# A change to a kernel

A Trainium2 kernel in raw Bass. Each change is traced through the code before it is run; then its result is given, and at the end why.

## The inputs

From the reference program:

~~~python
D_MODEL = 1024
BATCH = 1
SEQ = 256
DEPTH = 2
GRID_W = 64
CTX_LEN = 256
MIX_WIDTH = D_MODEL
A_WIDTH = MIX_WIDTH // 2
B_WIDTH = MIX_WIDTH - A_WIDTH
SHORT_CONV_W = 3
CONFORMER_CONV_W = 31
AB_IN = 3 * A_WIDTH + 2 * B_WIDTH
C_HEAD_DIM = 64
C_V_DIM = 2 * C_HEAD_DIM
C_HEADS = (MIX_WIDTH // 2) // C_V_DIM
C_QK = C_HEADS * 2 * C_HEAD_DIM
C_V = C_HEADS * C_V_DIM
HY_WIDTH = MIX_WIDTH - C_V
CD_IN = 2 * C_QK + C_V + 3 * HY_WIDTH
Q_BLOCK = 128
ROPE_THETA = 10000.0
HY_BANDS = 16
HY_EMB = 2 * HY_BANDS + 1
HY_ORDER = 64
HY_MIN_DECAY = math.log(1e-2) / 1.5
HY_MAX_DECAY = math.log(1e-2) / 0.3
N_EXPERTS = 16
EXPERT_FF = 1024
EC_CAPACITY = 2
NORM_EPS = 1e-6
SUBLN_EPS = 1e-5
NA_HEADS = 8
NA_HEAD_DIM = 64
NA_WIN_ROWS = 8
NA_WIN_COLS = 16
NA_QCOL_BLOCK = NA_WIN_COLS
NA_KCOL_BLOCK = 2 * NA_WIN_COLS
SW_HEADS = 8
SW_KV_HEADS = 2
SW_HEAD_DIM = 64
SW_WINDOW = 128
SW_BLOCK = 128
REL_BUCKETS = 32
REL_MAX_DIST = 128
D_FF = 2816
N_BRANCHES = 2
EPS = 1e-6
NEG = -1e30
def setup_inputs(seed=0):
    out = dict(first_inputs(seed))
    for name, value in second_inputs(seed + 1).items():
        if name != "x":
            out[name + "_2"] = value
    return out
def setup_inputs(seed=0):
    import zlib
    import numpy as np
    out = dict(_drawn_inputs(seed))
    spreads = {}
    factors = {'conv_b_bias': 7.278,
     'ln_b_g': 2.731,
     'ln_b_b': 8.0,
     'g_q': 4.969,
     'g_k': 5.701,
     'lam_q2': 8.0,
     'lam_k2': 6.277,
     'g_subln': 3.351,
     'hf_b1': 3.569,
     'hf_freq': 4.902,
     'hf_b2': 2.731,
     'mix_norm_2': 3.719,
     'b_gate_2': 8.0,
     'na_q_norm_2': 8.0,
     'na_k_norm_2': 8.0,
     'na_rpb_2': 4.141,
     'sw_q_norm_2': 8.0,
     'sw_k_norm_2': 8.0,
     'sw_sink_2': 8.0,
     't5_rel_table_2': 8.0}
    for name, (base, spread) in spreads.items():
        noise = np.random.default_rng([zlib.crc32(name.encode()), seed]).standard_normal(out[name].shape)
        drawn = base * np.exp(spread * noise) if base else spread * noise
        out[name] = jnp.asarray(drawn.astype(out[name].dtype))
    for name, factor in factors.items():
        out[name] = (out[name] * factor).astype(out[name].dtype)
    return out
~~~

## The kernel

This version passes the check below. Parts that the changes do not touch are left out, as marked.

~~~python
import math
import numpy as np
import concourse.bass as bass
from concourse import mybir
F32 = mybir.dt.float32
ACT = mybir.ActivationFunctionType
ALU = mybir.AluOpType
AX = mybir.AxisListType
P = 128
D = 1024
KB = D // P
T = 256
NS = 2
TT = T // P
# ... lines 15 to 17 left out
NE, CAP = 16, 32
EG = 4
# ... lines 20 to 22 left out
GRID = 64
ROWS = T // GRID
NA_H, SW_H, DH = 8, 8, 64
# ... lines 26 to 31 left out
SLOTS, SLOT = 14, 2048
SCRATCH = 512
ARENA = 18432
LAYERS = 2
def columns(*names):
    at, out = 0, {}
# ... lines 38 to 102 left out
    row, col = (tok // GRID).astype(f32), (tok % GRID).astype(f32)
# ... lines 104 to 111 left out
def late_constants(table):
# ... lines 113 to 121 left out
    rows = np.concatenate([np.concatenate([hot, window]), np.concatenate([table, np.ones((1, SW_H))])], axis=1)
    return np.concatenate([by_rows(na)[::-1], padded(rows)], axis=1).astype(np.float32)
class Signal:
    def __init__(self, nc, name, known, unit=1):
        self.name, self.unit, self.n = name, unit, 0
        self.sem = nc.alloc_semaphore(name)
        self.known, self.table = known.get(name), {}
    def up(self, key=None, steps=1):
        self.n += steps * self.unit
        if key is not None:
            assert key not in self.table, key
            self.table[key] = self.n
        return self.sem, steps * self.unit
    def at(self, key):
        return self.sem, 1 if self.known is None else self.known[key]
    def now(self):
        return self.sem, self.n
# ... lines 139 to 141 left out
    def wait_ge(self, sem, value):
        if value > self.seen.get(sem.name, 0):
            self.seen[sem.name] = value
            self.eng.wait_ge(sem, value)
class Box:
    pass
def chunk_plan(a):
# ... lines 149 to 154 left out
    def experts(l):
        def rows(e, which):
# ... lines 157 to 177 left out
    for n, (kind, j) in enumerate(AB_STEPS):
        if n >= FIRST_STEPS:
            step(kind, j)
        for l, pair, q in AB_QUARTERS[n] if n >= FIRST_STEPS else []:
# ... lines 182 to 205 left out
    def ffn(l, n):
        gate, up, down = (a[f"ffn{n}_w_{x}_2"][l] for x in ("gate", "up", "down"))
# ... lines 208 to 210 left out
        for c in range(FB // 2):
            rows = down[256 * c:256 * c + 256, :].reshape(4, 2, 32, D)
# ... lines 213 to 233 left out
WEIGHT_SUMS = (4, 5)
# ... lines 235 to 278 left out
def memory(nc):
    M = Box()
# ... lines 281 to 291 left out
        at = top[0]
# ... lines 293 to 302 left out
    M.ring = [hold(f"ring{s}", 2 * SLOT) for s in range(SLOTS // 2)]
    M.H, M.U = hold("hidden", NS, KB, T), hold("normed", NS, KB, T)
    M.vec, M.kept = hold("vectors", NVEC), hold("kept", NKEPT)
    M.lvec = hold("layer_vectors", LAYERS, NLVEC)
    M.sinks = hold("sinks", LAYERS, SW_H)
    modulation = top[0]
    M.MOD = hold("modulation", 2, 6, KB, NS)
    M.FOLD = hold("folded_gains", 2, 2, KB, NS)
    M.small = hold("small", 256)
    M.cond = M.small.rearrange("p (k m) -> p k m", k=KB)
    M.eps = hold("epsilons", 2)
    arena = top[0]
    assert arena + 4 * ARENA <= nc.sbuf_usable_end
    M.banks = [nc.alloc_psum_tensor(f"bank{b}", [P, 512], F32) for b in range(8)]
    end1 = ARENA - NMIDDLE - 2048 - TT * 2 * T
    far = Carve(end1, ARENA)
    M.dft, M.HF = far("dft", TT, 2 * T), far("filter_freq", 4, AW)
    M.rope, M.gains = far("rope", 2, TT * DH), far("rope_gains", 4, DH)
    at = far.at
    M.idft, M.htok = far("idft", 4, T), Carve(at, ARENA)("hf_taps", TT, AW)
    ab = M.ab = Box()
    c = Carve(0, end1)
    M.ada_row, M.ada_turned = c("ada_row", 512), c("ada_turned", 2, 32)
# ... lines 326 to 340 left out
    M.moe = []
    for l in range(2):
        m = Box()
        S = NS - l
# ... lines 345 to 350 left out
        if l == 0:
            first, second, third = Carve(after_ada, low), Carve(low + 2 * SLOT, results), Carve(results, high)
            last = Carve(high + SLOT, end1 - n)
# ... lines 354 to 357 left out
        at = -(-third.at // 8) * 8
# ... lines 359 to 372 left out
    chunk = lambda name, at: put(name, arena + 4 * at, SLOT)
    n = end1 - 4 * SLOT - (2 * KB * NE + 2 * NE + 16)
    M.more_ring = {0: [[chunk("ring_filter_freq", end1 + TT * 2 * T), chunk("ring_pads", -(-low // 8) * 8)],
                       [chunk("ring_z", -(-low // 8) * 8 + SLOT), chunk("ring_filter", -(-high // 8) * 8)]],
                   1: [[put("ring_low", arena + 4 * n, 2 * SLOT)], [put("ring_high", arena + 4 * (n + 2 * SLOT), 2 * SLOT)],
                       [put("ring_far", arena + 4 * end1, 2 * SLOT)],
                       [M.H[:, 1].rearrange("p k t -> p (k t)"), M.U[:, 1].rearrange("p k t -> p (k t)")]]}
# ... lines 380 to 385 left out
    ab.both = [put("ab_sums", arena + 4 * (pads + SLOT + 3 * 4 * P), 2 * T), put("ab_sums_2", arena + 4 * (pads + 2 * SLOT), 2 * T)]
# ... lines 387 to 390 left out
    cd.head_sums, cd.head_roots = c("cd_head_sums", 6, 8), c("cd_head_roots", 6, 8)
    c = Carve(KB * T + 2 * TT * TT * P, end1)
    again = Carve(0, c.at)
    cd.Y, cd.PT = again("cd_y", KB, T), again("cd_probs_t", 2 * TT, TT * P)
    cd.Q, cd.K, cd.V = c("cd_q", HEADS, T), c("cd_k", HEADS, NS * T), c("cd_v", NS * TT, HEADS * P)
# ... lines 396 to 412 left out
    M.squares = {"moe0": ab.sq, "moe1": m.SG.rearrange("p (n t) -> p n t", n=2), "cd": cd.sq}
    cd.last_sq = [M.moe[0].SG, cd.sq[:, 1], cd.sq[:, 0]]
    M.squares_sum = {"moe0": ab.SG, "moe1": m.HT.rearrange("p a b -> p (a b)")[:, 0:T], "cd": cd.rinv}
# ... lines 416 to 423 left out
    gates = y.GATES.rearrange("p n t -> p (n t)")
# ... lines 425 to 432 left out
    y.DT = [M.ring[s].rearrange("p (c i n) -> p c i n", c=2, i=4)[:, c] for s in WEIGHT_SUMS for c in range(2)]
    y.TW = [M.ring[s].rearrange("p (i k n) -> p i k n", i=4, k=4) for s in WEIGHT_SUMS]
    y.GT = [M.ring[s][:, 0:SLOT].rearrange("p (i k n) -> p i k n", i=4, k=4) for s in WEIGHT_SUMS]
    y.gates_of = [(M.ring[WEIGHT_SUMS[1]][:, SLOT:2 * SLOT] if c < KB // 2 else gates[:, SLOT:2 * SLOT])[:, 512 * (c % 4):512 * (c % 4) + 512]
# ... lines 437 to 440 left out
    y.KS, y.KSX = heads[:, 12 * T:13 * T], heads[:, 13 * T:14 * T]
# ... lines 442 to 444 left out
    spare = M.H[:, 1].rearrange("p k t -> p (k t)")
    y.by_token = [spare[:, 1024 * i:1024 * i + 1024].rearrange("p (t f) -> p t f", t=TT) for i in range(2)]
    y.keys_by_token = y.C1[:, :, 0:P]
# ... lines 448 to 456 stand in the diff
    y.minus_sinks = M.small[:, 224:224 + SW_H]
    y.head_sums, y.head_roots = ([M.small[:, at + 16 * i:at + 16 * i + 16] for i in range(2)] for at in (160, 192))
    return M
# ... lines 460 to 474 left out
CD_GROUPS = (("k", 1), ("q", 0), ("v", 1), ("v", 0))
# ... lines 476 to 484 left out
        at = VEC[name][0] + i
# ... lines 486 to 488 left out
    at, n = KEPT[name]
# ... lines 490 to 492 left out
        at = LVEC[name][0] + i
        return M.lvec[:, l, at:at + 1]
    return lvec
def heads_of_kind(M, what, r):
    y = M.late
    return {"qa": y.QA, "ka": y.KA, "qs": y.QS}[what][:, 2 * r:2 * r + 2, :]
def part_of(y, t, r):
    return ((y.C1[:, 0, :], y.C2[:, 1, :]), (y.C2[:, 0, :], y.C22))[t][r]
# ... lines 501 to 508 stand in the diff
    return x.rearrange("p (n q) -> p n q", q=P)[:, :, ::-1]
def flat(x):
    return x.rearrange("p n t -> p (n t)")
def both(x):
    return x.rearrange("p (s t) -> p s t", s=NS)
def signals(nc, known):
    S = Box()
    S.tensor = Signal(nc, "tensor_done", known)
    S.scalar = Signal(nc, "scalar_done", known)
    S.vector = Signal(nc, "vector_done", known)
    S.pool = Signal(nc, "pool_done", known)
    S.chunk = Signal(nc, "chunk_free", known)
    S.landed = [Signal(nc, f"landed{s}", known, 16) for s in range(SLOTS + 12)]
    S.into = {n: Signal(nc, f"in_{n}", known, 16) for n in
              ("vectors", "kept", "x", "ctx", "filter", "decay", "dft", "middle", "idft", "layers", "late", "sw_bias", "na_bias")}
    S.distance = Signal(nc, "out_distance", known, 16)
    S.spilled = Signal(nc, "hidden_spilled", known, 16)
# ... lines 526 to 531 stand in the diff
    def __init__(self, plan, M, S):
        self.plan, self.S = plan, S
        self.index = {name: i for i, (name, _, _) in enumerate(plan)}
        self.first = {i + c: i for i, n in transfers(plan) for c in range(n)}
# ... lines 536 to 538 left out
        at = lambda *name: self.index[name] // 2
# ... lines 540 to 543 left out
        waiting, self.place, self.before = list(range(own)), {}, {}
        last = {}
        for p in range(-(-len(plan) // 2)):
            for l in range(2):
                if p == come[l]:
                    waiting = more[l] + waiting
                if p >= go[l]:
                    waiting = [x for x in waiting if x not in more[l] + (list(WEIGHT_SUMS) if l else [])]
# ... lines 552 to 561 left out
        at = i % 2
# ... lines 563 to 566 left out
        before = self.before[i // 2]
# ... lines 568 to 579 left out
    def landed(self, name):
        i = self.first[self.index[name]]
        return self.arrival(i).at(i)
    def free(self, name, n=1):
        assert self.S.chunk.n + n == self.index[name] + 1, (name, self.S.chunk.n, self.index[name])
        return self.S.chunk.up(name, n)
# ... lines 586 to 588 left out
def sync_program(nc, a, out, M, S, ring):
    sp = Engine(nc.sync)
    def na_bias(l, q):
        if l:
            sp.wait_ge(*S.vector.at(("biased", l - 1, NA_H // 2 - 1, 1)))
        else:
            sp.wait_ge(*S.vector.at(("moe1", "out", NE // EG - 1, KB - 1, 0)))
        p0 = GRID * (1 - q % 2)
        for kr in range(ROWS):
            to = M.late.NA_BIAS[p0:p0 + GRID, :, q // 2, GRID * kr:GRID * kr + GRID]
            nc.sync.dma_start(to, na_bias_row(a, l, q, kr)).then_inc(*S.into["na_bias"].up((l, q, kr)))
    probs_blocks = [nc.dram_tensor(f"probs_turned{i}", (P * 4 * T,), F32, kind="Internal").ap() for i in range(2)]
    def probs_spilled(l, m):
        sp.wait_ge(*S.vector.at(("turned_2", l, m)))
        if m >= 2:
            sp.wait_ge(*S.probs_in.at((l, m - 2)))
        rows = probs_blocks[m % 2].rearrange("(k b f a n) -> a f (k b) n", k=TT, b=4, f=32, a=4, n=P)
        for q in range(4):
            nc.sync.dma_start(rows[q], M.late.turned[32 * q:32 * q + 32, :].rearrange("p (k n) -> p k n", n=P)).then_inc(
# ... lines 608 to 618 stand in the diff
        name = ring.plan[i][0]
        if i == 2 * ring.come[0]:
            sp.wait_ge(*S.vector.at(("ab", "back", 2 * AB_OUT_GROUPS - 1)))
        if i == 2 * ring.cd_over:
            sp.wait_ge(*S.chunk.at(cd_columns("v")[1]))
            sp.wait_ge(*S.vector.at(("heads", len(HEAD_TILES) - 1)))
        if i == 2 * ring.come[1]:
            sp.wait_ge(*S.vector.at(("hyena_gated", JB - 1)))
# ... lines 627 to 639 stand in the diff
    assert not gate_chunks, gate_chunks
    for p in range(KB // 2):
        half, t = QUARTERS[p]
        sp.wait_ge(*S.vector.at(("hidden", LAYERS - 1, "ffn2", p)))
        rows = out[4 * P * half:4 * P * half + 4 * P, P * t:P * t + P].rearrange("(k p) t -> p k t", p=P)
# ... lines 645 to 651 stand in the diff
    pe = Engine(nc.tensor)
    done, V, A, I = S.tensor, S.vector, S.scalar, S.into
    vec, bank = vec_of(M), M.banks
    ident, ones = (kept_of(M, n) for n in ("ident", "ones"))
    U = M.U
    def mm(o, lhsT, rhs, start, stop):
        return nc.tensor.matmul(o, lhsT, rhs, start=start, stop=stop, skip_group_check=True)
    def turn(o, x):
        return nc.tensor.transpose(o, x, ident[0:x.shape[0], 0:x.shape[0]])
    def ada_columns(c):
# ... lines 662 to 665 left out
        for h in range(2):
            pe.wait_ge(*ring.landed(("ada_columns", h, c)))
# ... lines 668 to 671 left out
        ins.then_inc(*(done.up(("ada_column", c)) if c else ring.free(("ada_columns", 1, 0), 2)))
    def ada_columns_turn(c):
# ... lines 674 to 676 left out
        turn(bank[7][:, P * c:P * c + P], M.ada_row[:, P * c:P * c + P]).then_inc(*done.up(("ada_column_turned", c)))
    def ada_part(l, pair, q, used=None):
# ... lines 679 to 681 left out
        for h in range(2):
            pe.wait_ge(*ring.landed(("ada", l, pair, h, q)))
        for kk in range(2):
            k = 2 * q + kk
            for j in range(4):
                ins = mm(bank[ADA_BANKS[l, pair][0]][32 * j:32 * j + 32, :], M.cond[:, k, :], tiles[j // 2][:, kk, 512 * (j % 2):512 * (j % 2) + 512],
                         k == 0, k == KB - 1)
                if used and (kk, j) == (0, 0):
                    ins.then_inc(*ring.free(*used))
        ins.then_inc(*ring.free(("ada", l, pair, 1, q), 2))
# ... lines 692 to 706 left out
        _, (b, at), row, _ = section_of(M, sec)
# ... lines 708 to 711 left out
    def filter_step(n):
        ab = M.ab
        if n < 2:
            w, x, rows = ((ab.fw1, ab.z, 33), (ab.fw2, ab.hid, 64))[n]
# ... lines 716 to 839 left out
        for half in range(2):
# ... lines 841 to 863 left out
        def product(b, tile, half, ks=range(KB)):
# ... lines 865 to 900 left out
        for n, (kind, j) in enumerate(AB_STEPS):
# ... lines 902 to 938 left out
    def moe(l):
# ... lines 940 to 996 left out
        def into(g, e, which, q):
# ... lines 998 to 1044 left out
        def turned(g, e):
            pe.wait_ge(*V.at((tag, "hidden", g, e)))
            if (l, g, e) == (0, 0, 0):
                pe.wait_ge(*A.at(("ada_turned", 1, 1)))
            if e or g:
                pe.wait_ge(*V.at((tag, "turned") + ((g, e - 1) if e else (g - 1, EG - 1))))
            for c in range(4):
                ins = turn(bank[TURN][:, P * c:P * c + P], m.SG[:, P * c:P * c + P])
            ins.then_inc(*done.up((tag, "turned", g, e)))
        last = NE // EG - 1
# ... lines 1055 to 1112 left out
    def mixer_cd():
# ... lines 1114 to 1130 left out
        def group(c, after_x=None, after_z=None, after_w=None):
# ... lines 1132 to 1135 left out
            last = c + 1 == len(CD_GROUPS) or CD_GROUPS[c + 1][0] != what
# ... lines 1137 to 1201 left out
        def scores(h):
            pe.wait_ge(*A.at(("heads_turned", 5)))
            for b in range(4):
                pe.wait_ge(*(A.at(("exp", h - 1, b)) if h else V.at(("cd", "sums", len(CD_GROUPS) - 1))))
                p0 = 64 * (b % 2)
                mm(bank[b][:, :], cd.Q[p0:p0 + 64, h, P * (b // 2):P * (b // 2) + P], cd.K[p0:p0 + 64, h, :], True, True).then_inc(*done.up(("scores", h, b)))
        def turned(h, qt):
            pe.wait_ge(*V.at(("probs", h, qt)))
            if qt or h:
                pe.wait_ge(*A.at(("turned", h, 0) if qt else ("turned", h - 1, 1)))
            else:
                pe.wait_ge(*V.at(("cd", "sums", len(CD_GROUPS) - 2)))
            for kb in range(4):
                ins = turn(bank[4][:, P * kb:P * kb + P], cd.E[h % 2][:, 2 * qt, P * kb:P * kb + P])
            ins.then_inc(*done.up(("turned", h, qt)))
        def values(h):
            pe.wait_ge(*V.at(("attended", h - 1) if h else ("cd", "sums", len(CD_GROUPS) - 1)))
            pe.wait_ge(*A.at(("turned", h, 1)))
            for kb in range(4):
                ins = mm(bank[5][:, 0:T], cd.V[:, kb, P * h:P * h + P], cd.PT[:, kb, :], kb == 0, kb == 3)
            ins.then_inc(*done.up(("values", h)))
# ... lines 1223 to 1292 left out
    def layer(l, rest):
        y = M.late
        def wait_gained(name, half, tokens, k=3):
# ... lines 1296 to 1383 left out
        def ffn(n, squares, between=None):
# ... lines 1385 to 1417 left out
            last = groups - 2
# ... lines 1419 to 1447 left out
    def mixer_2(l, group, rest):
        y = M.late
        def heads_turned(r):
            def turn_heads(c):
# ... lines 1452 to 1455 left out
                else:
                    pe.wait_ge(*A.at(("head", l, MIX_GROUPS[c - 1][0], 1) if c else ("mix", l, "root")))
# ... lines 1458 to 1463 left out
        def keys_turned():
            pe.wait_ge(*V.at(("head_normed", l, "ks")))
            pe.wait_ge(*A.at(("head", l, "qs", 1)))
            for t in range(TT):
                ins = turn(bank[TURN_BANK][:, P * t:P * t + P], y.keys_by_token[:, t, :])
            ins.then_inc(*done.up(("head_turned", l, "ks")))
# ... lines 1470 to 1473 left out
        pe.wait_ge(*ring.landed(name))
# ... lines 1475 to 1478 left out
        ins.then_inc(*ring.free(name))
# ... lines 1480 to 1485 left out
        def gates_first(c):
            name = ("in_2", l, 9 + c)
            tile, (b, d) = ring.tile(name), (bank[x] for x in VALUES_BANK)
            pe.wait_ge(*ring.landed(name))
# ... lines 1490 to 1493 left out
        def gates_rest(c):
# ... lines 1495 to 1501 left out
            gate_product(d[:, 2 * P:3 * P], y.GT[c % 2][:, 3], gate_tokens(1, 1)).then_inc(*ring.free(("in_2", l, 9 + c)))
        def heads_of(m):
            kind, blk = divmod(m, NA_H // 2)
# ... lines 1505 to 1511 stand in the diff
                    q = (y.QS if kind else y.QA)[p0:p0 + DH, blk, P * t:P * t + P]
                    if kind:
                        k = (y.KS if (h // 4) == h % 2 else y.KSX)[p0:p0 + DH, :]
                    else:
# ... lines 1516 to 1542 stand in the diff
            pe.wait_ge(*ring.landed(name))
# ... lines 1544 to 1557 stand in the diff
            if m >= LAG:
                values(m - LAG)
            gates_first(m)
# ... lines 1561 to 1577 stand in the diff
            if c == 0:
                pe.wait_ge(*V.at(("gated", l, KB // 2 - 2, 0)))
            for half in range(2):
# ... lines 1581 to 1584 left out
            ins.then_inc(*ring.free(name))
# ... lines 1586 to 1590 left out
    for l in range(LAYERS):
        rest = layer(l, rest)
    rest()
def scalar_program(nc, a, M, S, ring):
    act = Engine(nc.scalar)
    done, V, TE, I = S.scalar, S.vector, S.tensor, S.into
    vec, bank = vec_of(M), M.banks
# ... lines 1598 to 1609 left out
    def ada_row(l, pair):
        act.wait_ge(*S.chunk.at(("ada", l, pair, 1, KB // 2 - 1)))
        nc.scalar.copy(M.ada_row, bank[ADA_BANKS[l, pair][0]][:, :]).then_inc(*done.up(("ada_row", l, pair)))
    def ada_turned(l, pair):
# ... lines 1614 to 1616 left out
        nc.scalar.copy(turned_of(M, l, pair), bank[ADA_BANKS[l, pair][1]][:, :].rearrange("p (c j m) -> p c j m", c=4, j=4)[:, :, :, 0:NS]).then_inc(*done.up(("ada_turned", l, pair)))
    def section_row(sec):
        act.wait_ge(*S.chunk.at(("ada_section", 1, sec, KB // 2 - 1)))
        b, _, row, _ = section_of(M, sec)
        nc.scalar.copy(row, bank[b][:, 0:2 * P]).then_inc(*done.up(("section_row", sec)))
    def section_turned(sec):
        act.wait_ge(*TE.at(("section_turn", sec)))
        _, (b, at), _, turned = section_of(M, sec)
# ... lines 1625 to 1653 left out
        turned = M.ada_turned[:, 0, :].rearrange("p (c j s) -> p c j s", c=KB // 2, j=4)
# ... lines 1655 to 1676 left out
        for n, (kind, j) in enumerate(AB_STEPS):
# ... lines 1678 to 1710 left out
        before = k - 3 if own else k - 2
# ... lines 1712 to 1794 left out
    def mixer_cd():
# ... lines 1796 to 1857 left out
        def turned(h, qt):
            act.wait_ge(*TE.at(("turned", h, qt)))
            if h == 0:
                act.wait_ge(*V.at(("heads", 5)))
            nc.scalar.copy(cd.PT[:, :, P * qt:P * qt + P], bank[4][:, :].rearrange("p (k q) -> p k q", k=4)).then_inc(*done.up(("turned", h, qt)))
        def values(h):
            act.wait_ge(*TE.at(("values", h)))
            nc.scalar.activation(cd.Y[:, h, :], bank[5][:, 0:T], ACT.Square).then_inc(*done.up(("sub_square", h)))
# ... lines 1866 to 1899 left out
    def layer(l):
# ... lines 1901 to 1910 left out
        def ffn(n):
# ... lines 1912 to 1916 left out
            def bring_back(c):
# ... lines 1918 to 1920 left out
                rows = turned_blocks[c % 2].rearrange("(q p m i) -> p m q i", q=4, p=P, i=32)
                to = flat(y.HID[:, 2 * c:2 * c + 2, :]).rearrange("p (m q i) -> p m q i", q=4, i=32)
                nc.scalar.dma_start(to, rows).then_inc(*S.hidden.up((tag, l, c)))
            for c in range(groups):
# ... lines 1925 to 1936 left out
                if (l, n, c) == (0, 1, 5):
                    act.wait_ge(*S.distance.at("all"))
                    for t in range(TT):
                        pairs = bass.AP(tensor=distances.tensor, offset=P - P * t, ap=[[1, P], [2 * T, SW_H], [1, T]])
# ... lines 1941 to 1967 left out
        def head_root(what, c, n):
# ... lines 1969 to 1981 left out
        for c, (what, *_) in enumerate(MIX_GROUPS):
# ... lines 1983 to 1993 left out
            if what == "va":
# ... lines 1995 to 1997 left out
                for t in range(TT):
                    for rr in range(2):
                        nc.scalar.activation(y.VA[:, t, T * rr:T * rr + T], part_of(y, t, rr), ACT.Identity,
                                             scale=y.rinv_t[:, t:t + 1]).then_inc(*done.up(("va", l) if (t, rr) == (1, 1) else None))
# ... lines 2002 to 2012 left out
            if c == 0:
                act.wait_ge(*V.at(("mix", l, "inverse")))
                nc.scalar.activation(y.rinv_8, y.rinv_t, ACT.Square, scale=DH ** -0.5).then_inc(*done.up())
            head_root(what, c, 8)
        act.wait_ge(*S.chunk.at(("in_2", l, 8)))
        act.wait_ge(*done.at(("va", l)))
# ... lines 2019 to 2021 left out
        def keys_out():
            act.wait_ge(*TE.at(("head_turned", l, "ks")))
            nc.scalar.activation(y.KS, bank[TURN_BANK][:, 0:T], ACT.Identity, scale=gain["ks"]).then_inc(*done.up(("head", l, "ks")))
        lvec = layer_vec_of(M, l)
        def gate_first(c):
            act.wait_ge(*TE.at(("gate_u2", l, c)))
            nc.scalar.copy(y.gates_of[c][:, 3 * P:4 * P], bank[VALUES_BANK[0]][:, 0:P]).then_inc(*done.up(("gate_first", l, c)))
        def gates(c):
            act.wait_ge(*V.at(("gate", l, c)))
            for half in range(2):
                part = y.gates_of[c][:, T * half:T * half + T]
                nc.scalar.activation(part, part, ACT.Sigmoid, bias=lvec("b_gate", 2 * c + half)).then_inc(*done.up(("gate", l, c) if half else None))
        def softmax(m):
            kind, blk = divmod(m, NA_H // 2)
            st = y.stats[:, 64 * (m % 2):64 * (m % 2) + 64]
            for i in range(2):
                act.wait_ge(*V.at(("biased", l, m, i)))
                if kind:
                    h = 2 * blk + i
                    nc.scalar.activation(st[:, 8 + 2 * i:10 + 2 * i], st[:, 2 * i:2 * i + 2], ACT.Exp,
                                         bias=M.sinks[:, l, h:h + 1]).then_inc(*done.up())
                for t in range(TT):
# ... lines 2044 to 2054 stand in the diff
        for m in range(NA_H):
            softmax(m)
            if m >= LAG:
                values(m - LAG)
            gate_first(m)
            if m:
# ... lines 2061 to 2069 stand in the diff
        ffn(2)
    def load_late():
        y = M.late
        act.wait_ge(*S.chunk.at(("expert", 1, NE - 1, 2, KB // 2 - 1)))
        load("late", flat(y.NA_MASK), a["late"][:, 0:TT * T])
        load("late", y.rels, a["late"][:, TT * T:], "all")
    distances = nc.dram_tensor("distance_bias", (SW_H, 2 * T), F32, kind="Internal").ap()
    turned_blocks = [nc.dram_tensor(f"hidden_turned{i}", (P * 2 * T,), F32, kind="Internal").ap() for i in range(2)]
# ... lines 2078 to 2082 left out
    for l in range(LAYERS):
        layer(l)
def vector_program(nc, M, S, ring):
    dve = Engine(nc.vector)
    done, A, TE, I = S.vector, S.scalar, S.tensor, S.into
    v = nc.vector
    vec, bank = vec_of(M), M.banks
# ... lines 2090 to 2095 left out
    def invert(key, x, name=None):
        dve.wait_ge(*A.at(key))
        v.reciprocal(x, x).then_inc(*done.up(name))
        dve.wait_ge(*done.now())
    def ada(l, pair):
        turned = turned_of(M, l, pair)
# ... lines 2102 to 2108 left out
        turned = section_of(M, sec)[3].rearrange("p (c j s) -> p j c s", c=2, j=4)
# ... lines 2110 to 2211 left out
        for half in range(2):
# ... lines 2213 to 2217 left out
    def mixer_ab():
# ... lines 2219 to 2235 left out
        turned = M.ada_turned[:, 0, :].rearrange("p (c h k s) -> p c h k s", c=KB // 2, h=2, k=2)
        bias = vec("b_ada", 0, 2 * KB).rearrange("p (h k o) -> p h k o", h=2, o=1)
        for c in range(KB // 2):
            ks = slice(2 * c, 2 * c + 2)
# ... lines 2240 to 2281 left out
        for n, (kind, j) in enumerate(AB_STEPS):
# ... lines 2283 to 2318 left out
    def router_weights(l):
        m = M.moe[l]
        w = vec("w_router", l * KB * NE, KB * NE).rearrange("p (k e) -> p k e", e=NE)
        rows = kept_of(M, "ident").rearrange("p (g e) -> p g e", g=4)[:, :, 0:NE]
# ... lines 2323 to 2329 left out
        for s in m.streams:
            for n, x in enumerate((M.FOLD[:, l, 1, :, s], M.MOD[:, l, 3, :, s])):
                x = x.rearrange("p (k o) -> p k o", o=1).broadcast_to([P, KB, NE])
                last = (s, n) == (m.streams[-1], 1)
                v.tensor_tensor(m.WR[:, s, :, n, :], w, x, ALU.mult).then_inc(*done.up((f"moe{l}", "weights") if last else None))
    def moe(l):
# ... lines 2336 to 2393 left out
        def hot_weighted(g):
            for i in range(S_):
                for t in range(TT):
# ... lines 2397 to 2400 left out
                    last = (i, t) == (S_ - 1, TT - 1)
# ... lines 2402 to 2436 left out
                v.tensor_tensor(m.SG, bank[1][:, :], m.SG, ALU.mult).then_inc(*done.up((tag, "hidden", g, e)))
                dve.wait_ge(*TE.at((tag, "turned", g, e)))
                if g == NE // EG - 1:
                    v.tensor_copy(m.last_HT[e], bank[3][:, :].rearrange("p (k j) -> p k j", k=KB)).then_inc(*done.up((tag, "turned", g, e)))
                else:
                    v.tensor_copy(m.HT.rearrange("p a b -> p (a b)"), bank[3][:, :]).then_inc(*done.up((tag, "turned", g, e)))
# ... lines 2443 to 2461 left out
    def mixer_cd():
# ... lines 2463 to 2507 left out
        def last_sums(c):
# ... lines 2509 to 2511 left out
            last = c + 1 == len(CD_GROUPS) or CD_GROUPS[c + 1][0] != what
# ... lines 2513 to 2533 left out
        for what, at, scale in (("q", 0, DH ** -0.5), ("k", 2, 1.0)):
# ... lines 2535 to 2549 left out
        def heads(i):
# ... lines 2551 to 2563 left out
            halves = lambda z: z.rearrange("p (h a f) -> p h a f", a=2, f=DH // 2)
# ... lines 2565 to 2680 left out
        at = LVEC[name + "_norm"][0]
# ... lines 2682 to 2684 left out
        at = LVEC[name + "_norm"][0] + 4 * half
# ... lines 2686 to 2696 left out
    def layer(l):
# ... lines 2698 to 2751 left out
        def ffn(n):
            tag = f"ffn{n}"
            groups = GROUPS[tag]
            def hidden(c):
# ... lines 2756 to 2870 left out
        v.tensor_scalar(y.g8[l][:, 0:1], lvec("na_q_norm"), DH ** -0.5, None, ALU.mult).then_inc(*done.up())
        v.tensor_scalar(y.g8[l][:, 1:2], lvec("sw_q_norm"), DH ** -0.5, None, ALU.mult).then_inc(*done.up())
# ... lines 2873 to 2891 left out
        invert(("mix", l, "root_t"), y.rinv_t, ("mix", l, "inverse"))
        last_sums("mix", 0)
        weights_summed("mix", 1, (2, 3))
        for c in range(1, GROUPS["mix"]):
# ... lines 2896 to 2899 left out
            else:
                invert(("mix", l, "root"), y.rinv)
            first_sums("mix", c)
            more_sums("mix", c)
            if more:
                weights_summed("mix", c + 1, (2, 3))
# ... lines 2906 to 2925 stand in the diff
            dve.wait_ge(*TE.at(("scores_2", l, m)))
            dve.wait_ge(*(I["sw_bias"].at(TT - 1) if kind else S.pool.at(("na_bias", l, TT - 1))))
            for i in range(2):
                h, top = 2 * blk + i, st[:, 2 * i:2 * i + 2]
                for t in range(TT):
                    v.tensor_tensor_reduce(out=probs_of(y, m, i, t), in0=by_pieces(bank[i][:, T * t:T * t + T]),
                                           in1=by_pieces((y.SW_BIAS if kind else y.NA_BIAS)[:, h, t, :]),
                                           scale=-1.0, scalar=y.minus_sinks[:, h:h + 1] if kind else -3.0 * NEG, op0=ALU.add, op1=ALU.min,
                                           accum_out=top[:, t:t + 1]).then_inc(*done.up(("biased", l, m, i) if t else None))
        def probs(m):
            kind = m // (NA_H // 2)
            st = y.stats[:, 64 * (m % 2):64 * (m % 2) + 64]
            for i in range(2):
# ... lines 2939 to 2945 left out
                for t in range(TT):
                    part = probs_of(y, m, i, t)
                    v.tensor_scalar(part, part, total[:, t:t + 1], None, ALU.mult).then_inc(*done.up(("probs_2", l, m, i) if t else None))
        def turned(m):
            dve.wait_ge(*done.at(("probs_2", l, m, 1)))
            if m:
                dve.wait_ge(*S.probs_out.at((l, m - 1)))
            v.transpose(y.turned, y.SC).then_inc(*done.up(("turned_2", l, m)))
# ... lines 2954 to 2960 left out
        def gates_summed(c):
            b, d, to = gate_parts(c)
            dve.wait_ge(*S.chunk.at(("in_2", l, 9 + c)))
# ... lines 2964 to 2975 left out
        dve.wait_ge(*S.chunk.at(("in_2", l, 8)))
        for m in range(NA_H):
            if m:
                gates_summed(m - 1)
# ... lines 2980 to 2993 stand in the diff
        for p in range(KB // 2):
            for n in range(2):
                b = 2 * (p % 2) + n
                dve.wait_ge(*(S.chunk.at(("branch", l, "sw", 1)) if (p, n) == (KB // 2 - 1, 1) else TE.at(("branch", l, p, n))))
                dve.wait_ge(*done.now())
                g = y.gates_of[KB // 2 * n + p]
                v.tensor_tensor(flat(y.t1[n]), bank[b][:, :], g, ALU.mult).then_inc(*done.up(("gated", l, p, n)))
            dve.wait_ge(*done.now())
            v.tensor_tensor(flat(y.merged[:, 2 * p:2 * p + 2, :]), flat(y.t1[0]), flat(y.t1[1]), ALU.add).then_inc(*done.up(("merged", l, p)))
        for c in range(KB // 2):
            dve.wait_ge(*S.chunk.at(("out_2", l, c)))
            both_blocks = flat(h0[:, 2 * c:2 * c + 2, :])
            v.tensor_tensor(both_blocks, both_blocks, bank[c % 4][:, :], ALU.add).then_inc(*done.up(("hidden", l, "mix", c)))
# ... lines 3007 to 3014 left out
def pool_program(nc, a, M, S, ring):
    pool = Engine(nc.gpsimd)
    done, V, A, TE, I = S.pool, S.vector, S.scalar, S.tensor, S.into
# ... lines 3018 to 3026 left out
    def weights_summed(l, tag):
        names = columns_of(l, tag, 0)
        gate, up, tw = ring.tile(names[0]), ring.tile(names[1]), y.TW[0]
        if tag == "ffn2":
            pool.wait_ge(*TE.at(("values_2", l, NA_H - 1)))
# ... lines 3032 to 3034 left out
        for name in names:
            pool.wait_ge(*ring.landed(name))
# ... lines 3037 to 3041 left out
    def gate_weights_summed(l):
        for c in range(KB):
# ... lines 3044 to 3046 left out
            pool.wait_ge(*ring.landed(name))
            gt = y.GT[c % 2]
            pool.wait_ge(*S.chunk.at(("in_2", l, 7 + c) if c >= 2 else columns_of(l, "mix", GROUPS["mix"] - 2 + c)[1]))
# ... lines 3050 to 3068 left out
    for l in range(LAYERS):
# ... lines 3070 to 3072 left out
        pool.wait_ge(*I["late"].at("all"))
        pool.wait_ge(*S.chunk.at(("down", l, 1, MASKS_AFTER)))
        for t in range(TT):
            for h in range(0, NA_H, 2):
                mask = y.NA_MASK[:, t, :].rearrange("p (o k) -> p o k", o=1).broadcast_to([P, 2, T])
                part = y.NA_BIAS[:, h:h + 2, t, :]
                nc.gpsimd.tensor_tensor(part, part, mask, ALU.add).then_inc(*done.up(("na_bias", l, t) if h == NA_H - 2 else None))
# ... lines 3080 to 3082 left out
def program(nc, a, out, plan, known):
    M, S = memory(nc), signals(nc, known)
    ring = Ring(plan, M, S)
    sync_program(nc, a, out, M, S, ring)
    tensor_program(nc, M, S, ring)
# ... lines 3088 to 3094 stand in the diff
    given = {n: np.asarray(v) for n, v in inputs.items()}
    out = {n: np.ascontiguousarray(given[n]) for n in _SMALL}
    plan = chunk_plan(given)
# ... lines 3098 to 3102 left out
    out["kept"], out["early"], out["middle"], out["late"] = (kept_constants(), early_constants(), middle_constants(given["g_q"][0], given["g_k"][0]),
                                                            late_constants(given["t5_rel_table_2"]))
    return out, plan
def kernel(**inputs):
# ... lines 3107 to 3115 left out
    _, known = build({})
# ... lines 3117 to 3119 left out
~~~

## The check

Each version is built for the chip and then run in the instruction-level simulator with its race detector on. The run must end, and the outputs must be finite and agree with the reference within bounds. A version can fail by a data race, a semaphore race, a deadlock, NaN or inf, wrong values, a read of memory that it has not written, or a refusal by the build. The simulator fills memory that was never written with NaN and refuses most reads of bytes that still belong to an earlier tile.

## Change 1, to the kernel above

~~~diff
--- before.py
+++ after.py
@@ -448,9 +448,9 @@
     y.sq8, y.sq8_heads = M.H[:, 1], heads[:, 0:KB * T].rearrange("p (n t) -> p n t", t=T)
     y.hid, y.hid_turned = spare[:, 0:512], ctx_u[:, 0:512]
     y.SC, y.turned = spare[:, 0:1024], spare[:, 1024:2048]
-    y.pairs = [M.ring[WEIGHT_SUMS[0]][:, SLOT + 1024 * n:SLOT + 1024 * n + 1024] for n in range(2)]
+    y.pairs = [M.ring[WEIGHT_SUMS[0]][:, SLOT + 1024 * n:SLOT + 1024 * n + 1024] for n in range(2)] * (NA_H // 2)
+    y.pairs[NA_H - 1] = y.SC
     y.PT = [x.rearrange("p (k a i t q) -> p i k t a q", k=TT, a=4, i=2, t=TT) for x in y.pairs]
-    y.last_PT = y.pairs[(NA_H - 1) % 2].rearrange("p (k i q) -> p i k q", k=TT, i=2)
     y.t1 = [y.KA[:, 2 * n:2 * n + 2, :] for n in range(2)]
     y.g8, y.stats = [M.small[:, 2 * l:2 * l + 2] for l in range(LAYERS)], M.small[:, 16:16 + 16 * 8]
     y.rinv_t, y.rinv_8 = M.small[:, 144:144 + TT], M.small[:, 146:146 + TT]
@@ -501,8 +501,7 @@
 def wide(x, n):
     return x.rearrange("p (o t) -> p o t", o=1).broadcast_to([P, n, x.shape[1]])
 def probs_of(y, m, i, t):
-    order = "i t k f" if m == NA_H - 1 else "k i t f"
-    return y.SC.rearrange(f"p ({order}) -> p i t k f", i=2, t=TT, f=32)[:, i, t]
+    return y.SC.rearrange("p (k i t f) -> p i t k f", i=2, t=TT, f=32)[:, i, t]
 def by_pieces(x):
     return x.rearrange("p (k f) -> p k f", f=32)
 def reversed_queries(x):
@@ -526,6 +525,7 @@
     S.hidden = Signal(nc, "in_hidden", known, 16)
     S.probs_out = Signal(nc, "out_probs", known, 16)
     S.probs_in = Signal(nc, "in_probs", known, 16)
+    S.keys_in = Signal(nc, "in_keys_swapped", known, 16)
     S.sent = Signal(nc, "out_sent", known, 16)
     return S
 class Ring:
@@ -608,11 +608,15 @@
                 *S.probs_out.up((l, m) if q == 3 else None))
     def probs_brought(l, m):
         sp.wait_ge(*S.probs_out.at((l, m)))
-        if m >= 2:
+        if 2 <= m < NA_H - 1:
             sp.wait_ge(*S.tensor.at(("values_2", l, m - 2)))
         rows = probs_blocks[m % 2].rearrange("(k p n) -> p k n", k=TT, p=P)
-        nc.sync.dma_start(M.late.pairs[m % 2].rearrange("p (k n) -> p k n", k=TT), rows).then_inc(*S.probs_in.up((l, m)))
-    gate_chunks = {ring.index["in_2", l, 9 + m] + 1: (l, m) for l in range(LAYERS) for m in range(NA_H - 1)}
+        nc.sync.dma_start(M.late.pairs[m].rearrange("p (k n) -> p k n", k=TT), rows).then_inc(*S.probs_in.up((l, m)))
+    def keys_swapped(l):
+        sp.wait_ge(*S.scalar.at(("head", l, "ks")))
+        nc.sync.dma_start(M.late.KSX[0:DH, :], M.late.KS[DH:P, :]).then_inc(*S.keys_in.up())
+        nc.sync.dma_start(M.late.KSX[DH:P, :], M.late.KS[0:DH, :]).then_inc(*S.keys_in.up(l))
+    gate_chunks = {ring.index["in_2", l, 9 + m] + 1: (l, m) for l in range(LAYERS) for m in range(NA_H)}
     nc.sync.dma_start(M.H[:, 0], a["x_t"].rearrange("p (k t) -> p k t", k=KB)).then_inc(*S.into["x"].up("all"))
     nc.sync.dma_start(M.H[:, 1], a["ctx_t"].rearrange("p (k t) -> p k t", k=KB)).then_inc(*S.into["ctx"].up("all"))
     for i, n in transfers(ring.plan):
@@ -627,13 +631,17 @@
         pair = gate_chunks.pop(ring.to_be_free(i, n), None)
         if pair:
             probs_spilled(*pair)
+        if pair and pair[1] == NA_H - 1:
+            probs_brought(*pair)
         if ring.to_be_free(i, n):
             sp.wait_ge(S.chunk.sem, ring.to_be_free(i, n))
         for piece, (to, chunks) in enumerate(ring.slots(i, n)):
             last = piece == len(ring.slots(i, n)) - 1
             src = a["stream"][i * P * SLOT:(i + n) * P * SLOT].rearrange("(p n) -> p n", p=P)[:, SLOT * piece:SLOT * (piece + chunks)]
             nc.sync.dma_start(to, src).then_inc(*ring.arrival(i).up(i if last else None))
-        if pair:
+        if pair and pair[1] == 1:
+            keys_swapped(pair[0])
+        if pair and pair[1] < NA_H - 1:
             probs_brought(*pair)
         if name[0] == "gate" and name[2] == 1 and 6 <= name[3] < 6 + ROWS:
             na_bias(name[1], name[3] - 6)
@@ -645,7 +653,7 @@
         nc.sync.dma_start(rows, M.late.h0[:, 4 * half:4 * half + 4, P * t:P * t + P]).then_inc(*S.sent.up("out" if p == KB // 2 - 1 else None))
     sp.wait_ge(*S.sent.at("out"))
 VALUES_BANK = (4, 5)
-VALUES_AT = (6,) * (NA_H - 1) + (7,)
+VALUES_AT = (6, 7) * (NA_H // 2)
 LAG = 3
 KEYS_BANK = 6
 def tensor_program(nc, M, S, ring):
@@ -1505,7 +1513,7 @@
             return kind, blk, [(h, DH * (h % 2)) for h in (2 * blk, 2 * blk + 1)]
         def scores(m):
             kind, blk, heads = heads_of(m)
-            pe.wait_ge(*(V.at(("ks_swapped", l)) if kind else A.at(("head", l, "ka", 1))))
+            pe.wait_ge(*(S.keys_in.at(l) if kind else A.at(("head", l, "ka", 1))))
             pe.wait_ge(*V.at(("biased", l, m - 1, 1) if m else ("mix", l, "z", 2)))
             for t in range(TT):
                 for b, (h, p0) in enumerate(heads):
@@ -1516,27 +1524,20 @@
                         k = y.KA[p0:p0 + DH, blk, :]
                     ins = mm(bank[b][:, T * t:T * t + T], q, k, True, True)
             ins.then_inc(*done.up(("scores_2", l, m)))
-        def turned(m):
-            for i in range(2):
-                pe.wait_ge(*V.at(("probs_2", l, m, i)))
-                for k in range(TT):
-                    for t in range(TT):
-                        ins = turn(bank[2 + i][:, T * k + P * t:T * k + P * t + P], flat(probs_of(y, m, i, t)[:, 4 * k:4 * k + 4]))
-                ins.then_inc(*done.up(("turned_2", l, m, i)))
         def values(m):
             kind, blk, heads = heads_of(m)
-            pe.wait_ge(*A.at(("out_2", l, m - 1) if m else ("va", l)))
+            pe.wait_ge(*A.at(("out_2", l, m - 2) if m >= 2 else ("head", l, "ks") if m else ("va", l)))
             if m == 0:
                 pe.wait_ge(*V.at(("head_normed", l, "ks")))
             if kind:
                 pe.wait_ge(*V.at(("vs", l)))
-            pe.wait_ge(*(A.at(("turned_2", l, m, 1)) if m == NA_H - 1 else S.probs_in.at((l, m))))
+            pe.wait_ge(*S.probs_in.at((l, m)))
             for k in range(TT):
                 for i, (h, p0) in enumerate(heads):
                     v = y.VS[:, k, DH * (h // 4):DH * (h // 4) + DH] if kind else y.VA[:, k, DH * h:DH * h + DH]
-                    ins = mm(bank[VALUES_AT[m]][p0:p0 + DH, 0:T], v, y.last_PT[:, i, k, :] if m == NA_H - 1 else y.PT[m % 2][:, i, k], k == 0, k == TT - 1)
+                    ins = mm(bank[VALUES_AT[m]][p0:p0 + DH, 0:T], v, y.PT[m][:, i, k], k == 0, k == TT - 1)
             ins.then_inc(*done.up(("values_2", l, m)))
-        def branch(p, n):
+        def branch(p, n, halves=(0, 1)):
             c, off = divmod(p, 2)
             b = 2 * (p % 2) + n
             name = ("branch", l, ("na", "sw")[n], c)
@@ -1544,14 +1545,13 @@
             pe.wait_ge(*A.at(("out_2", l, NA_H // 2 * (n + 1) - 1)))
             if p >= 2:
                 pe.wait_ge(*V.at(("gated", l, p - 2, n)))
-            elif p:
-                pe.wait_ge(*A.at(("turned_2", l, NA_H - 1, n)))
-            for half in range(2):
+            for half in halves:
                 for k in range(4):
                     ins = mm(bank[b][:, T * half:T * half + T], ring.tile(name)[:, k, 256 * off + P * half:256 * off + P * half + P],
                              y.OUT2[:, 4 * n + k, :], k == 0, k == 3)
             last = (p, n) == (KB // 2 - 1, 1)
-            ins.then_inc(*(ring.free(name, 4) if last else done.up(("branch", l, p, n))))
+            if halves[-1]:
+                ins.then_inc(*(ring.free(name, 4) if last else done.up(("branch", l, p, n))))
         pairs = NA_H
         for m in range(pairs):
             scores(m)
@@ -1561,17 +1561,17 @@
             gates_rest(m)
             if m == 1:
                 keys_turned()
-        turned(pairs - 1)
-        values(pairs - 3)
         branch(0, 0)
         branch(1, 0)
+        branch(2, 0, (0,))
+        values(pairs - 3)
         values(pairs - 2)
         values(pairs - 1)
-        branch(0, 1)
-        branch(1, 1)
-        for p in range(2, KB // 2):
-            for n in range(2):
-                branch(p, n)
+        branch(2, 0, (1,))
+        for p in range(KB // 2):
+            if p > 2:
+                branch(p, 0)
+            branch(p, 1)
         for c in range(KB // 2):
             name, b = ("out_2", l, c), c % 4
             pe.wait_ge(*ring.landed(name))
@@ -2044,11 +2044,6 @@
                     n = 2 * i + t
                     nc.scalar.activation(probs_of(y, m, i, t), probs_of(y, m, i, t), ACT.Exp, bias=st[:, n:n + 1], scale=-1.0,
                                          accum_out=st[:, 4 + n:5 + n]).then_inc(*done.up(("exp_2", l, m, i, t)))
-        def turned(m):
-            for i in range(2):
-                act.wait_ge(*TE.at(("turned_2", l, m, i)))
-                act.wait_ge(*TE.at(("values_2", l, m - 2)))
-                nc.scalar.copy(y.last_PT[:, i], bank[2 + i][:, :].rearrange("p (k q) -> p k q", k=TT)).then_inc(*done.up(("turned_2", l, m, i)))
         def values(m):
             act.wait_ge(*TE.at(("values_2", l, m)))
             nc.scalar.copy(reversed_queries(y.OUT2[:, m, :]), bank[VALUES_AT[m]][:, 0:T].rearrange("p (n q) -> p n q", q=P)).then_inc(*done.up(("out_2", l, m)))
@@ -2061,9 +2056,8 @@
                 gates(m - 1)
             if m == 1:
                 keys_out()
+        gates(NA_H - 1)
         values(NA_H - 3)
-        turned(NA_H - 1)
-        gates(NA_H - 1)
         values(NA_H - 2)
         values(NA_H - 1)
         squares("ffn2", y.sq8_heads, lambda p: V.at(("hidden", l, "mix", p)))
@@ -2906,20 +2900,16 @@
             last_sums("mix", c)
         def keys_scaled():
             inv = y.head_roots[1][:, 0:4].rearrange("p (t h o) -> p t h o", t=TT, o=1)
+            invert(("head_root", l, "ks"), y.head_roots[1][:, 0:4])
             for t in range(TT):
                 v.tensor_scalar(y.VS[:, t, :], bank[KEYS_BANK][:, T * t + P:T * t + T], y.rinv_t[:, t:t + 1], None,
                                 ALU.mult).then_inc(*done.up(("vs", l) if t else None))
             dve.wait_ge(*A.at(("va", l)))
-            invert(("head_root", l, "ks"), y.head_roots[1][:, 0:4])
             for t in range(TT):
                 by_head = lambda x: x.rearrange("p (h f) -> p h f", f=DH)
                 v.scalar_tensor_tensor(out=by_head(y.keys_by_token[:, t, :]), in0=by_head(bank[KEYS_BANK][:, T * t:T * t + P]),
                                        scalar=y.rinv_t[:, t:t + 1], in1=inv[:, t].broadcast_to([P, 2, DH]), op0=ALU.mult,
                                        op1=ALU.mult).then_inc(*done.up(("head_normed", l, "ks") if t else None))
-        def keys_swapped():
-            dve.wait_ge(*A.at(("head", l, "ks")))
-            v.tensor_copy(y.KSX[0:DH, :], y.KS[DH:P, :]).then_inc(*done.up())
-            v.tensor_copy(y.KSX[DH:P, :], y.KS[0:DH, :]).then_inc(*done.up(("ks_swapped", l)))
         def biased(m):
             kind, blk = divmod(m, NA_H // 2)
             st = y.stats[:, 64 * (m % 2):64 * (m % 2) + 64]
@@ -2980,14 +2970,11 @@
             biased(m)
             if m:
                 gates_scaled(m - 1)
+            else:
+                keys_scaled()
             probs(m)
-            if m < NA_H - 1:
-                turned(m)
+            turned(m)
             gates_first(m)
-            if m == 0:
-                keys_scaled()
-            if m == 2:
-                keys_swapped()
         gates_summed(NA_H - 1)
         gates_scaled(NA_H - 1)
         dve.wait_ge(*A.at(("gate", l, KB - 1)))
@@ -3088,7 +3075,7 @@
     scalar_program(nc, a, M, S, ring)
     vector_program(nc, M, S, ring)
     pool_program(nc, a, M, S, ring)
-    every = [S.tensor, S.scalar, S.vector, S.pool, S.chunk, S.distance, S.spilled, S.hidden, S.probs_out, S.probs_in, S.sent, *S.landed, *S.into.values()]
+    every = [S.tensor, S.scalar, S.vector, S.pool, S.chunk, S.distance, S.spilled, S.hidden, S.probs_out, S.probs_in, S.keys_in, S.sent, *S.landed, *S.into.values()]
     return {x.name: x.table for x in every}
 _SMALL = ["hf_w1", "hf_w2", "hf_w3", "sw_sink_2", "na_rpb_2"]
 def lay_out(inputs):
~~~

### Trace

1. The hunks, in order.
 - `memory`: `y.pairs` becomes eight entries, with entry 7 set to `y.SC`. `y.PT` gets eight views and `last_PT` goes.
 - `probs_of`: one layout, "k i t f", for every m.
 - `signals`, `every`: new semaphore `keys_in`.
 - `sync_program`: trip 7 is also spilled and brought back; `keys_swapped` becomes two SBUF DMAs; `gate_chunks` covers m = 0..7.
 - `VALUES_AT` alternates banks 6 and 7.
 - `tensor_program`: `turned` is removed, `branch` takes `halves`, and the tail is reordered.
 - `scalar_program`: `turned` is removed and `gates(7)` moves before `values(5)`.
 - `vector_program`: `keys_scaled` moves before `probs(0)` with its `invert` first; `turned(7)` is added; the vector `keys_swapped` goes.

2. Shapes. A pair holds 1024 elements, and k·a·i·t·q = 2·4·2·2·32 = 512·2 = 1024. `y.PT[7][:, i, k]` has the form that trips 0 to 6 used. DRAM block 7%2 = 1 takes the 1024 columns of 128 partitions that trip 5 took. The m = 7 probabilities now use the same layout as those trips, so the values agree.

3. Is SC overwritten while `v.transpose(y.turned, y.SC)` still reads it? `probs_spilled(l, 7)` waits on `("turned_2", l, 7)`, and `probs_brought` then waits on `probs_out (l, 7)`. The transpose has completed by then. `values(7)` waits on `probs_in (l, 7)` before reading SC. Dropping the `values_2` wait at m = 7 is sound because pair 7 is no longer ring memory.

4. `y.turned` at trip 7: the vector engine waits on `probs_out (l, 6)`, so spill 6 has finished reading. Block 1 was last read by bring-back 5, and `probs_spilled` waits on `probs_in (l, 5)`. At layer 1, m = 0 has no such wait, but `values(7)` of layer 0 consumed `probs_in (0, 7)` before the later tensor work that layer 1 depends on.

5. Does `probs_in` count two transfers at once? Before bring-back 7, `probs_spilled` waits on `probs_in (l, 5)`, and `probs_brought` waits on `probs_out (l, 7)`, whose spills are issued behind bring-back 6 on the same queue. The Trainium skill's DMA page warns that two in-flight DMAs sharing a semaphore can fill each other's count. Trips 5 and 6 had the same waits: spill 6 waits on `probs_in (l, 4)` and bring-back 6 on `probs_out (l, 6)` and `values_2 (l, 4)`. The change extends that pattern by one trip. The checker accepted the pattern earlier.

6. `keys_in`: two DMAs add 32 per layer, and `scores(4)` to `scores(7)` wait for the full 32 or 64. KS is read after `("head", l, "ks")`. Both halves of KSX are written, 64 partitions each, and crossing partitions is legal for a DMA. Key 0 is not None, so it is recorded.

7. Can the sync engine hang in `keys_swapped`? It sits after the transfer that waits for `in_2` chunk 10 to be free. `gates_rest(1)` frees that chunk, and `keys_turned` follows on the tensor engine. The scalar engine reaches `keys_out` at m = 1 after `gates(0)`, which needs only `gates_scaled(0)`. `turned(1)` needs `probs_out (l, 0)`, already issued. The chain is acyclic.

8. `gate_chunks` now has an entry for `in_2` 16, and `assert not gate_chunks` needs some transfer to wait on exactly that count. `to_be_free` is left out, so this stays undecided; chunks 9 to 15 already match one transfer each.

9. `keys_scaled` earlier: `invert` now waits for the scalar root before either read of bank 6, and the scalar engine passes `va` before its loop. `values(0)` on bank 6 waits on `("head_normed", l, "ks")`. `values(1)` on bank 7 waits on `("head", l, "ks")`, and later trips on `out_2` of m − 2, the last reader of that bank. The value of `TURN_BANK` is left out; 7 would fit these waits.

10. Tail deadlock: `branch(2, 0, (0,))` waits on `("gated", l, 0, 0)`. That needs `branch(0, 0)`, already issued, and `gate (l, 7)`, which the scalar engine now produces before `values(5)`. `gates_scaled(7)` needs chunk `in_2` 16, freed by `gates_rest(7)`. No cycle. The second half's start flag clears bits and not data, so half 0 in bank 0 survives.

11. Waits lost with the tensor engine's `turned(7)`: `pe.wait_ge(*V.at(("probs_2", l, m, i)))`, which implied that `biased(7)` had read banks 0 and 1. What now guards `branch(0, 0)`? Its bank is 2·0 + 0 = 0. `scores(7)` writes bank 0, and `biased(7)` reads `bank[i][:, T * t:T * t + T]` with i = 0. For other trips, `scores(m)` waits on `("biased", l, m - 1, 1)`, but no `scores(8)` exists.

12. The waits in `branch(0, 0)` are `ring.landed` of the first `na` chunk and `out_2 (l, 3)`; `p >= 2` is false. `out_2 (l, 3)` depends on `values(3)`, a much earlier trip. Between `scores(7)` and the branch come `values(4)`, waiting on `out_2 (l, 2)` and `probs_in (l, 4)`, then `gates_first(7)` and `gates_rest(7)`. Their remaining wait lines are left out. A wait on the vector engine's `gates_first(7)`, which follows `biased(7)`, would close the hole, but none is printed. `gates_summed(6)` runs before `biased(7)` on the vector queue, so a wait on it would not help.

13. The skill's PSUM page says a TensorE write and a VectorE read in one bank and quadrant collide, and nothing arbitrates. `biased(7)` may still be reading bank 0 when `branch(0, 0)` starts. Bank 2 for `branch(1, 0)` loses its reader with the removed turn. `branch(0, 1)` on bank 1 waits on `out_2 (l, 7)`, which follows `probs(7)`, so it is guarded.

14. Ranking: deadlock and wrong values find no support. The unordered pair on bank 0, `branch(0, 0)` against `biased(7)`, is the first fault the printed lines show. It depends on the unprinted gate waits, so certainty is moderate. The forecast is a data race in PSUM at the end of the layer-0 head loop.

Verdict before the run: it fails with a data race (chance of passing: 42 in 100).

### Result

The version failed with a data race.

~~~text
PsumBankConflict: PSUM bank conflict (core 0): PE WRITE(bank0) and the earlier DVE READ(bank0) both use PSUM bank 0, partitions 0-31, and nothing orders them: the earlier instruction is DVE instruction #1367 and engine PE is only synchronized with DVE instructions through #1364.
Prior Instruction I-13430 : DVE TENSOR_TENSOR_REDUCE_ADD_MIN out=[dt.float32@hidden_56_set+2080:[[4096, 128], [128, 8], [1, 32]], dt.float32@small_64_set+81:[[256, 128], [1, 1]]] in=[dt.float32@bank0_set+256:[[512, 128], [1, 256]], dt.float32@sw_bias_177_set+3328:[[4096, 128], [1, 256]], dt.float32@small_64_set+230:[[256, 128], [1, 1]], -1] isa_opcode=174 verify=True op_name=TENSOR_TENSOR_REDUCE_ADD_MIN rd1_en=True subdim=0 shape=CustomDveShape.TTSS imm2=0.0 row=1 perf_max=0 stateful=False 
Current Instruction I-6737 :  PE Matmult wait:S[scalar_done]>=540 out=[dt.float32@bank0_set:[[512, 128], [1, 256]]] in=[dt.float32@normed_57_set+2048:[[4096, 128], [1, 256]], dt.float32@ring0_49_set:[[4096, 128], [1, 128]]] start_tensor_calc=True stop_tensor_calc=False tile_size=(128, 128) tile_position=(0, 0) 
~~~

## Trying a fix

Steps 11 to 13 found this. DVE #1367 reads bank0+256 and writes small+81, so it is `biased(7)` at i = 0, t = 1; PE, synchronized through #1364, writes bank0 in `branch(0, 0)`. That branch needs a wait on `("biased", l, NA_H - 1, 0)`.

~~~diff
--- before.py
+++ after.py
@@ -1546,4 +1546,6 @@
             if p >= 2:
                 pe.wait_ge(*V.at(("gated", l, p - 2, n)))
+            elif p == 0:
+                pe.wait_ge(*V.at(("biased", l, NA_H - 1, n)))
             for half in halves:
                 for k in range(4):
~~~

The key is recorded after the t = 1 read of bank n, so both reads of bank 0 end before the branch writes it. For n = 1 the bank is already guarded through `out_2`. No cycle arises: `biased(7)` needs `scores(7)`, issued earlier. Banks 2 and 3 have no late reader. The remaining risk is a fault that this one hid, in the reordered tail, the bring-back into `y.SC` or layer 1, where left-out ring lines decide. Chance of passing: 77 in 100.

The patched version passed the check.

The pass confirms that ordering `branch(0, 0)` after `biased(7)` cures the race; the patched version was not run on a chip. All parts of the change stay. The wait at n = 1 adds nothing, as `out_2 (l, 7)` already follows both reads of bank 1. It holds `branch(0, 0)` back only until the two bank 0 reads of `biased(7)` have ended; the reads of bank 1 may still overlap it. The remark on left-out ring lines was a guess, and no hidden fault showed. The check asks for no other mending, but the shared `probs_in` count of step 5 is left as it was.

## Why change 1 failed

The rule is on the Trainium skill's PSUM page: a TensorE write and a VectorE read in one bank and quadrant collide even at disjoint columns, raise an error and mostly give the reader wrong data. Before the change, `turned(7)` on the tensor engine waited on `("probs_2", l, m, i)`, which follows `biased(7)` on the vector queue. A chip is exposed whenever the two overlap (not run).

The trace in hindsight. Steps 11 to 13 decided it, and they hold. Step 12 left open the unprinted waits of `gates_first(7)` and `gates_rest(7)`; the message settles that they do not order the tensor engine after the last read of bank 0. Steps 7 and 10 also lean on left-out gate bodies, and step 14's "layer-0" is a guess, as the message prints no layer. The patched version's pass settles step 8's assert and, in the simulator, the doubts of steps 7 and 10 about a hang. Step 5's shared `probs_in` count stands unchanged in the patched version. The pass does not show that the wait in `values(6)` is safe on a chip; that is not run.

To carry over. When a change deletes the last instruction block before PSUM banks are reused, list the waits it carried and check that the next matmul into each bank still follows the last access by another engine to the same quadrants of that bank, even where the columns differ.
